# A change to a kernel

A Trainium2 kernel in Tile. Each change is traced through the code before it is run; then its result is given, and at the end why.

## The reference

~~~python
import math
import jax, jax.numpy as jnp
from jax import lax
import numpy as np
D_MODEL = 1024
BATCH = 1
SEQ = 1024
DEPTH = 1
PLE_DIM = 256
MIX_WIDTH = D_MODEL
POOL_WIDTH = MIX_WIDTH // 2
POOL_WINDOWS = (2, 4, 8, 16)
N_POOL_GROUPS = len(POOL_WINDOWS)
POOL_GROUP = POOL_WIDTH // N_POOL_GROUPS
HEAD_DIM = 64
ATTN_WIDTH = MIX_WIDTH - POOL_WIDTH
N_Q_HEADS = ATTN_WIDTH // HEAD_DIM
N_KV_HEADS = 2
GQA_GROUP = N_Q_HEADS // N_KV_HEADS
KV_WIDTH = N_KV_HEADS * HEAD_DIM
IN_WIDTH = POOL_WIDTH + ATTN_WIDTH + 2 * KV_WIDTH
WINDOW = 128
BLOCK = 128
D_FF = 4 * D_MODEL
LN_EPS = 1e-5
DEEPNORM_ALPHA = (2 * DEPTH) ** 0.25
DEEPNORM_BETA = (8 * DEPTH) ** -0.25
NEG_INF = -1e30
kernel_name = "hymba_pool_swa_deepnorm_layer"
def layer_norm(x, g, b):
    xf = x.astype(jnp.float32)
    mu = jnp.mean(xf, axis=-1, keepdims=True)
    xc = xf - mu
    var = jnp.mean(xc * xc, axis=-1, keepdims=True)
    y = xc * lax.rsqrt(var + LN_EPS) * g.astype(jnp.float32) + b.astype(jnp.float32)
    return y.astype(x.dtype)
def alibi_slopes(n_heads):
    h = jnp.arange(1, n_heads + 1, dtype=jnp.float32)
    return jnp.exp2(-8.0 * h / n_heads)
def pool_mixer(u, w_pool, pool_scale):
    B, S, _ = u.shape
    uf = u.astype(jnp.float32)
    cs = jnp.pad(jnp.cumsum(uf, axis=1), ((0, 0), (1, 0), (0, 0)))
    t = jnp.arange(S)
    outs = []
    for g, w in enumerate(POOL_WINDOWS):
        sl = slice(g * POOL_GROUP, (g + 1) * POOL_GROUP)
        c = cs[..., sl]
        lo = jnp.maximum(t + 1 - w, 0)
        win_sum = c[:, 1:] - c[:, lo]
        count = (t + 1 - lo).astype(jnp.float32)[None, :, None]
        outs.append(win_sum / count - uf[..., sl])
    d = jnp.stack(outs, axis=2).astype(u.dtype)
    y = jnp.einsum('bsgc,gcd->bsgd', d, w_pool).reshape(B, S, POOL_WIDTH)
    return y * pool_scale
def sliding_window_attention(q, k, v, sinks):
    B, S = q.shape[:2]
    nb = S // BLOCK
    qb = q.reshape(B, nb, BLOCK, N_KV_HEADS, GQA_GROUP, HEAD_DIM)
    def band(a):
        ab = a.reshape(B, nb, BLOCK, N_KV_HEADS, HEAD_DIM)
        prev = jnp.pad(ab, ((0, 0), (1, 0), (0, 0), (0, 0), (0, 0)))[:, :-1]
        return jnp.concatenate([prev, ab], axis=2)
    kb, vb = band(k), band(v)
    scale = 1.0 / math.sqrt(HEAD_DIM)
    scores = jnp.einsum('bnqkgd,bnjkd->bnkgqj', qb, kb).astype(jnp.float32) * scale
    qi = jnp.arange(BLOCK)
    kj = jnp.arange(2 * BLOCK)
    dist = (qi[:, None] + BLOCK - kj[None, :])
    in_band = (dist >= 0) & (dist < WINDOW)
    key_pos = jnp.arange(nb)[:, None] * BLOCK - BLOCK + kj[None, :]
    mask = in_band[None] & (key_pos >= 0)[:, None, :]
    slopes = alibi_slopes(N_Q_HEADS).reshape(N_KV_HEADS, GQA_GROUP)
    bias = -slopes[:, :, None, None] * dist.astype(jnp.float32)[None, None]
    scores = jnp.where(mask[None, :, None, None], scores + bias[None, None], NEG_INF)
    sink = sinks.astype(jnp.float32).reshape(1, 1, N_KV_HEADS, GQA_GROUP, 1, 1)
    m = jnp.maximum(jnp.max(scores, axis=-1, keepdims=True), sink)
    e = jnp.exp(scores - m)
    denom = jnp.sum(e, axis=-1, keepdims=True) + jnp.exp(sink - m)
    probs = (e / denom).astype(v.dtype)
    out = jnp.einsum('bnkgqj,bnjkd->bnqkgd', probs, vb)
    return out.reshape(B, S, ATTN_WIDTH)
def setup_inputs(seed: int = 0) -> dict:
    key = jax.random.key(seed)
    ks = jax.random.split(key, 16)
    f32 = jnp.float32
    def nrm(k, shape, std):
        return jax.random.normal(k, shape, f32) * std
    return {
        "x": nrm(ks[0], (BATCH, SEQ, D_MODEL), 1.0),
        "p": nrm(ks[1], (DEPTH, BATCH, SEQ, PLE_DIM), 1.0),
        "w_in": nrm(ks[2], (DEPTH, D_MODEL, IN_WIDTH), D_MODEL ** -0.5),
        "w_pool": nrm(ks[3], (DEPTH, N_POOL_GROUPS, POOL_GROUP, POOL_GROUP), POOL_GROUP ** -0.5),
        "pool_scale": 1.0 + nrm(ks[4], (DEPTH, POOL_WIDTH), 0.1),
        "attn_sinks": nrm(ks[5], (DEPTH, N_Q_HEADS), 0.5),
        "w_out": nrm(ks[6], (DEPTH, MIX_WIDTH, D_MODEL), MIX_WIDTH ** -0.5 * DEEPNORM_BETA),
        "ln1_g": 1.0 + nrm(ks[7], (DEPTH, D_MODEL), 0.05),
        "ln1_b": nrm(ks[8], (DEPTH, D_MODEL), 0.02),
        "w_ff1": nrm(ks[9], (DEPTH, D_MODEL, D_FF), D_MODEL ** -0.5),
        "w_ff2": nrm(ks[10], (DEPTH, D_FF, D_MODEL), D_FF ** -0.5 * DEEPNORM_BETA),
        "ln2_g": 1.0 + nrm(ks[11], (DEPTH, D_MODEL), 0.05),
        "ln2_b": nrm(ks[12], (DEPTH, D_MODEL), 0.02),
        "w_ple": nrm(ks[13], (DEPTH, PLE_DIM, D_MODEL), PLE_DIM ** -0.5),
        "w_ple_gate": nrm(ks[14], (DEPTH, D_MODEL, D_MODEL), D_MODEL ** -0.5),
        "b_ple_gate": nrm(ks[15], (DEPTH, D_MODEL), 0.02),
    }
def reference(x, p, w_in, w_pool, pool_scale, attn_sinks, w_out, ln1_g, ln1_b,
              w_ff1, w_ff2, ln2_g, ln2_b, w_ple, w_ple_gate, b_ple_gate):
    B, S, _ = x.shape
    h = x
    for i in range(DEPTH):
        z = h @ w_in[i]
        u_pool = z[..., :POOL_WIDTH]
        q = z[..., POOL_WIDTH:POOL_WIDTH + ATTN_WIDTH].reshape(B, S, N_Q_HEADS, HEAD_DIM)
        k = z[..., POOL_WIDTH + ATTN_WIDTH:POOL_WIDTH + ATTN_WIDTH + KV_WIDTH].reshape(B, S, N_KV_HEADS, HEAD_DIM)
        v = z[..., POOL_WIDTH + ATTN_WIDTH + KV_WIDTH:].reshape(B, S, N_KV_HEADS, HEAD_DIM)
        y_pool = pool_mixer(u_pool, w_pool[i], pool_scale[i])
        y_attn = sliding_window_attention(q, k, v, attn_sinks[i])
        mix = jnp.concatenate([y_pool, y_attn], axis=-1) @ w_out[i]
        h = layer_norm(DEEPNORM_ALPHA * h + mix, ln1_g[i], ln1_b[i])
        ff = jnp.square(jax.nn.relu(h @ w_ff1[i])) @ w_ff2[i]
        h = layer_norm(DEEPNORM_ALPHA * h + ff, ln2_g[i], ln2_b[i])
        gate = jax.nn.sigmoid(h @ w_ple_gate[i] + b_ple_gate[i])
        h = h + gate * (p[i] @ w_ple[i])
    return h
_drawn_inputs = setup_inputs
def setup_inputs(seed=0):
    import zlib
    import numpy as np
    out = dict(_drawn_inputs(seed))
    spreads = {}
    factors = {'attn_sinks': 8.0, 'ln1_b': 3.163, 'ln2_b': 3.22, 'b_ple_gate': 8.0}
    for name, (base, spread) in spreads.items():
        noise = np.random.default_rng([zlib.crc32(name.encode()), seed]).standard_normal(out[name].shape)
        drawn = base * np.exp(spread * noise) if base else spread * noise
        out[name] = __import__('jax').numpy.asarray(drawn.astype(out[name].dtype))
    for name, factor in factors.items():
        out[name] = (out[name] * factor).astype(out[name].dtype)
    return out
~~~

## The kernel

This version passes the check below.

~~~python
import concourse.bass as bass
import concourse.tile as tile
from concourse import mybir
from concourse.masks import make_identity
from concourse._compat import with_exitstack
from contextlib import ExitStack
F32 = mybir.dt.float32
F32R = mybir.dt.float32r
AF = mybir.ActivationFunctionType
ALU = mybir.AluOpType
P = 128
D = 1024
S = 1024
HALF = 512
NT = S // P
NK = D // P
DFF = 4096
NPAIR = DFF // P // 2
NQUAD = NPAIR // 2
NH = 8
HD = 64
LN_EPS = 1e-5
ALPHA = 2.0 ** 0.25
WINDOWS = (2, 4, 8, 16)
PAD = 16
SLOPES = [2.0 ** -(h + 1) for h in range(NH)]
FIRST = ((3, 0, 1), (0, 0, 2), (1, 0, 2), (2, 0, 2), (3, 1, 2), (0, 2, 4), (1, 2, 4), (3, 2, 4), (2, 2, 4), (0, 4, 8), (3, 4, 6), (1, 4, 8), (2, 4, 8), (3, 6, 8))
PRODUCTS = {
    1: (((0, 0, 1), (1, 1, 1)), ((0, 0, 1), (1, 1, 1)), ((0, 0, 1), (1, 1, 1))),
    2: (((1, 0, 1), (1, 1, 1)), ((0, 0, 1),), ((1, 0, 1), (1, 1, -1))),
    3: (((0, 0, 1),), ((0, 1, 1), (1, 1, -1)), ((0, 1, 1),)),
    4: (((1, 1, 1),), ((1, 0, 1), (0, 0, -1)), ((1, 0, 1),)),
    5: (((0, 0, 1), (0, 1, 1)), ((1, 1, 1),), ((0, 0, -1), (0, 1, 1))),
    6: (((1, 0, 1), (0, 0, -1)), ((0, 0, 1), (0, 1, 1)), ((1, 1, 1),)),
    7: (((0, 1, 1), (1, 1, -1)), ((1, 0, 1), (1, 1, 1)), ((0, 0, 1),)),
}
SEQUENCE = (1, 5, 4, 3, 7, 6, 2)
MERGE = {7: 4, 6: 3}
QORDER = (6, 7, 0, 1, 2, 3, 4, 5)
NKEEP = 2
STEPS = {
    "a11": ("11", "A", False),
    "s2": ("T2", "B", False),
    "s3": ("T3", "Y", False),
    "s1": ("T1", "Z", False),
    "a12": ("21", "A", True),
    "s4": ("22", "Z", True),
    "a22": ("T4", "Y", True),
}
BLOCK = {"a11": 0, "a12": 1, "a21": 2, "a22": 3}
NPRE = 8
PLAIN = 4
HALVES = (slice(0, HALF), slice(HALF, D))
NLAST = NPAIR - 4
AHEAD = 4
@with_exitstack
def layer(ctx, tc, xT, x, pT, w_in, w_pool, pscale, sinks, w_out, ln1, w1, w2, ln2, w_ple, w_gate, bgate, bias, rcount, out):
    nc = tc.nc
    PSUM = bass.MemoryType.PSUM
    cp = ctx.enter_context(tc.tile_pool(name="cp", bufs=1))
    sb = ctx.enter_context(tc.tile_pool(name="sb", bufs=1))
    uid = [0]
    def nm(s):
        uid[0] += 1
        return f"{s}_{uid[0]}"
    def big(shape, dt=F32R):
        return sb.tile(shape, dt, tag="c", bufs=6, name=nm("c"))
    def wt(shape, dt=F32R):
        return sb.tile(shape, dt, tag="w", bufs=2, name=nm("w"))
    def nat(shape, dt=F32):
        return sb.tile(shape, dt, tag="n", bufs=8, name=nm("n"))
    def stage(shape):
        return sb.tile(shape, F32, tag="st", bufs=2, name=nm("st"))
    def small(shape):
        return cp.tile(shape, F32, tag="sm", bufs=10, name=nm("sm"))
    def high(dst, src, scale=None):
        if scale is None:
            nc.scalar.copy(out=dst, in_=src)
        else:
            nc.scalar.mul(out=dst, in_=src, mul=scale)
    def low(eng, dst, src, hi):
        return eng.tensor_tensor(out=dst, in0=src, in1=hi.bitcast(F32), op=ALU.subtract)
    def load_split(dst_h, dst_l, src, shape, eng, st=None, queue=None):
        st = stage(shape) if st is None else st
        load = (queue or nc.sync).dma_start(out=st, in_=src)
        high(dst_h, st)
        low(eng, dst_l, st, dst_h)
        return load
    def mm3(o, ah, al, bh, bl, first, last, more=False):
        nc.tensor.matmul(o, ah, bh, start=first, stop=False, skip_group_check=more)
        nc.tensor.matmul(o, ah, bl, start=False, stop=False, skip_group_check=more)
        nc.tensor.matmul(o, al, bh, start=False, stop=last, skip_group_check=more)
    def add(o, a, b, op=ALU.add):
        nc.vector.tensor_tensor(out=o, in0=a, in1=b, op=op)
    ident = cp.tile([P, P], F32, name="ident")
    make_identity(nc, ident)
    mhalf = cp.tile([P, 1], F32, name="mhalf")
    nc.vector.memset(mhalf, -0.5)
    small([P, 16])
    cp.tile([P, 56], F32, name="pad0")
    nat([P, D])
    stage([P, D])
    wt([P, 2, NK, P])
    h_dram = [tc.dram_tile([P, D], F32, name=f"hd{n}") for n in range(NT)]
    t_dram = [tc.dram_tile([P, 4, 2 * P], F32, name=f"td{n}") for n in range(2 * NT)]
    s_dram = [tc.dram_tile([P, 2, HALF], F32, name=f"sd{q}") for q in range(NQUAD - NKEEP)]
    g_dram = {t: [tc.dram_tile([P, 2, HALF], F32, name=f"g{t}{i}") for i in range(2)] for t in ("T1", "T2", "T3", "T4")}
    f_dram = [tc.dram_tile([P, 2, 2, 2, HALF], F32, name=f"fd{q}") for q in range(NQUAD - NKEEP)]
    pa_ctx = ExitStack()
    pa = pa_ctx.enter_context(tc.tile_pool(name="pa", bufs=1))
    ps_ctx = ExitStack()
    ps = ps_ctx.enter_context(tc.tile_pool(name="ps", bufs=1, space=PSUM))
    def keep(shape, dt=F32R):
        return pa.tile(shape, dt, tag="k", bufs=3, name=nm("k"))
    def tmp(shape, dt=F32):
        return pa.tile(shape, dt, tag="tmp", bufs=1, name=nm("tmp"))
    def row(shape, dt=F32):
        return pa.tile(shape, dt, tag="h", bufs=6, name=nm("h"))
    wp = pa.tile([P, 2, 4, P], F32R, name="wp")
    tmp([P, 2, HALF])
    row([P, PAD + HALF])
    halo = pa.tile([P, 4, PAD], F32, name="halo")
    sink_sb = pa.tile([P, NH], F32, name="sink_sb")
    psc = pa.tile([P, 4], F32, name="psc")
    rc = pa.tile([P, PAD], F32, name="rc")
    nd = pa.tile([P, 2 * P], F32, name="nd")
    pa.tile([P, HALF], F32, tag="yl", bufs=1, name=nm("yl"))
    pa.tile([P, 64], F32, name="pad")
    keep([P, 2, 2, HALF])
    pa.tile([P, 2, 4, P], F32R, tag="pp", bufs=2, name=nm("pp"))
    def acc_ps():
        return ps.tile([P, HALF], F32, tag="mm", bufs=3, name=nm("mm"))
    def tr_ps():
        return ps.tile([P, 4, P], F32, tag="pt", bufs=2, name=nm("pt"))
    xs = [[big([P, 2, 4, HALF]) for _ in range(2)] for _ in range(2)]
    def load_x(t):
        for kp in range(4):
            d = xs[t][kp // 2][:, :, (kp % 2) * 2 : (kp % 2) * 2 + 2, :]
            load_split(d[:, 0], d[:, 1], xT[t, kp], None, nc.vector, nat([P, 2, HALF]))
    def z_mm(o, w, t, k):
        xk = xs[t][k // 4]
        mm3(o, w[:, 0, k, :], w[:, 1, k, :], xk[:, 0, k % 4, :], xk[:, 1, k % 4, :], k == 0, k == NK - 1)
    loads = []
    def z_tile(c, t, home=None):
        w = (home or wt)([P, 2, NK, P])
        loads.append(load_split(w[:, 0], w[:, 1], w_in[c], [P, NK, P], nc.vector))
        o = acc_ps()
        for k in range(NK):
            z_mm(o, w, t, k)
        return o
    def z_first():
        w = [wt([P, 2, NK, P]) for _ in range(2)] + [big([P, 2, NK, P])]
        raw = [stage([P, NK, P]) for _ in range(2)]
        xr = [nat([P, 2, HALF]) for _ in range(4)]
        raw.append(nat([P, NK, P]))
        def w_part(c, a, b):
            load_split(w[c][:, 0, a:b], w[c][:, 1, a:b], w_in[c, :, a:b], None, nc.vector, raw[c][:, a:b], nc.scalar if a == 0 else None)
        def x_part(a, b):
            d = xs[0][a // 4][:, :, a % 4 : a % 4 + b - a, :]
            load_split(d[:, 0], d[:, 1], xT[0, a // 2, :, a % 2 : a % 2 + b - a, :], None, nc.vector, xr[a // 2][:, a % 2 : a % 2 + b - a])
        for c, a, b in FIRST:
            if c < 3:
                w_part(c, a, b)
            else:
                x_part(a, b)
        os = [acc_ps() for _ in range(3)]
        for k in range(NK - 2):
            for c in range(3):
                z_mm(os[c], w[c], 0, k)
        for c in range(3):
            for k in range(NK - 2, NK):
                z_mm(os[c], w[c], 0, k)
        return os
    KH = [None] * 2
    def keys(t, o):
        KH[t] = keep([P, 2, 2, HALF])
        for g in range(2):
            r = slice(g * HD, (g + 1) * HD)
            high(KH[t][0:HD, 0, g, :], o[r, :])
            high(KH[t][HD:P, 0, g, :], o[r, :])
            low(nc.vector, KH[t][0:HD, 1, g, :], o[r, :], KH[t][0:HD, 0, g, :])
            low(nc.vector, KH[t][HD:P, 1, g, :], o[r, :], KH[t][HD:P, 0, g, :])
    VV = [None]
    def values(t, o):
        if t == 0:
            VV[0] = keep([P, NT, 2, 2, HD])
        vt = row([P, HALF])
        copied = nc.scalar.copy(out=vt, in_=o)
        pv = tr_ps()
        for b in range(4):
            nc.tensor.transpose(pv[:, b, :], vt[:, b * P : (b + 1) * P], ident)
        v4 = pv.rearrange("p b (g d) -> p b g d", g=2)
        dst = VV[0][:, 4 * t : 4 * t + 4]
        for g in range(2):
            high(dst[:, :, g, 0, :], v4[:, :, g, :])
            low(nc.vector, dst[:, :, g, 1, :], v4[:, :, g, :], dst[:, :, g, 0, :])
        return copied
    QQ = [[None] * 4 for _ in range(2)]
    def queries(t, half):
        for j in (2 * half, 2 * half + 1):
            o = first[2] if t == j == 0 else z_tile(2 + j, t, big if t == 0 and j == 1 else None)
            q = nat([P, 2, HALF], F32R)
            QQ[t][j] = q
            for i in range(2):
                r = slice(i * HD, (i + 1) * HD)
                sc = HD ** -0.5 / SLOPES[2 * j + i]
                high(q[0:HD, i, :], o[r, :], sc)
                nc.vector.scalar_tensor_tensor(
                    out=q[HD:P, i, :], in0=o[r, :], scalar=sc, in1=q[0:HD, i, :].bitcast(F32),
                    op0=ALU.mult, op1=ALU.subtract,
                )
    mixA = [None] * 2
    def attention(n):
        t, c = n // 4, (n % 4) * P
        yt = pa.tile([P, 4, P], F32, tag="y", bufs=2, name=nm("y"))
        lo = 0 if n else 1
        k0 = lo * P
        for g in range(2):
            e = pa.tile([P, 4, 2 * P + 1], F32, tag="e", bufs=2, name=nm("e"))
            st = small([P, 16])
            for j in range(2):
                s = ps.tile([P, 2, 2 * P], F32, tag="s", bufs=2, name=nm("s"))
                for i in range(2):
                    ql = QQ[t][2 * g + j][:, i, c : c + P]
                    if n % 4:
                        parts = [(slice(0, 2 * P), KH[t], c - P, 2 * P)]
                    elif n:
                        parts = [(slice(0, P), KH[t - 1], HALF - P, P), (slice(P, 2 * P), KH[t], c, P)]
                    else:
                        parts = [(slice(P, 2 * P), KH[t], c, P)]
                    for dst, kt, kk, kn in parts:
                        nc.tensor.matmul(s[:, i, dst], ql, kt[:, 0, g, kk : kk + kn], start=True, stop=False)
                        nc.tensor.matmul(s[:, i, dst], ql, kt[:, 1, g, kk : kk + kn], start=False, stop=True)
                for i in range(2):
                    h = 4 * g + 2 * j + i
                    nc.vector.tensor_tensor_reduce(
                        out=e[:, 2 * j + i, k0 : 2 * P], in0=s[:, i, k0 : 2 * P], in1=nd[:, k0 : 2 * P],
                        scale=-SLOPES[h], scalar=sink_sb[:, h : h + 1], op0=ALU.add, op1=ALU.min,
                        accum_out=st[:, 2 * j + i : 2 * j + i + 1],
                    )
            nc.gpsimd.tensor_copy(out=e[:, :, 2 * P], in_=sink_sb[:, 4 * g : 4 * g + 4])
            for i in range(4):
                nc.scalar.activation(
                    out=e[:, i, k0 : 2 * P + 1], in_=e[:, i, k0 : 2 * P + 1], func=AF.Exp,
                    bias=st[:, i : i + 1], scale=-1.0, accum_out=st[:, 8 + i : 9 + i],
                )
            nc.vector.reciprocal(out=st[:, 12:16], in_=st[:, 8:12])
            for i in range(4):
                nc.vector.tensor_scalar(
                    out=e[:, i, k0 : 2 * P], in0=e[:, i, k0 : 2 * P], scalar1=st[:, 12 + i : 13 + i], scalar2=None, op0=ALU.mult
                )
            av = ps.tile([P, HALF], F32, tag="av", bufs=1, name=nm("av"))
            for kb in range(lo, 2):
                pt = tr_ps()
                for i in range(4):
                    nc.tensor.transpose(pt[:, i, :], e[:, i, kb * P : (kb + 1) * P], ident)
                pp = pa.tile([P, 2, 4, P], F32R, tag="pp", bufs=2, name=nm("pp"))
                high(pp[:, 0], pt)
                low(nc.vector, pp[:, 1], pt, pp[:, 0])
                blk = n - 1 + kb
                nc.tensor.matmul(av, VV[0][:, blk, g], pp[:, 0], start=(kb == lo), stop=False)
                nc.tensor.matmul(av, VV[0][:, blk, g], pp[:, 1], start=False, stop=(kb == 1))
            yl = pa.tile([P, HALF], F32, tag="yl", bufs=1, name=nm("yl"))
            nc.scalar.copy(out=yl[0:HD], in_=av[HD:P, :])
            nc.vector.tensor_tensor(
                out=yt[g * HD : (g + 1) * HD].rearrange("p a b -> p (a b)"), in0=av[0:HD, :], in1=yl[0:HD], op=ALU.add
            )
        if n % 4 == 0:
            mixA[t] = big([P, 2, 4, HALF])
        m = mixA[t]
        high(m[:, 0, :, c : c + P], yt)
        low(nc.gpsimd, m[:, 1, :, c : c + P], yt, m[:, 0, :, c : c + P])
    mixP = [None] * 2
    nc.gpsimd.memset(halo, 0.0)
    steps = [(gi, t) for t in range(2) for gi in (3, 2, 1, 0)]
    ahead = []
    def pooling(n):
        for _ in range(n):
            while steps and len(ahead) < 2:
                gi, t = steps.pop(0)
                ahead.append((gi, t, z_tile(6 + gi, t)))
            pool_group(*ahead.pop(0))
    def pool_group(gi, t, o):
        win = WINDOWS[gi]
        u = row([P, PAD + HALF])
        nc.gpsimd.tensor_copy(out=u[:, 0:PAD], in_=halo[:, gi, :])
        nc.scalar.copy(out=u[:, PAD:], in_=o)
        if t == 0:
            nc.gpsimd.tensor_copy(out=halo[:, gi, :], in_=u[:, HALF : HALF + PAD])
        sums = [row([P, PAD + HALF]) for _ in range(2)]
        cur, a, side = 1, u, 0
        while cur < win:
            d0 = 2 * cur - 1
            b = sums[side]
            nc.gpsimd.tensor_tensor(out=b[:, d0:], in0=a[:, d0:], in1=a[:, d0 - cur : PAD + HALF - cur], op=ALU.add)
            a, side, cur = b, 1 - side, 2 * cur
        dd = sums[side][:, PAD:]
        nc.vector.scalar_tensor_tensor(
            out=dd, in0=a[:, PAD:], scalar=1.0 / win, in1=u[:, PAD:], op0=ALU.mult, op1=ALU.subtract
        )
        if t == 0:
            f = win - 1
            nc.gpsimd.tensor_tensor(out=dd[:, 0:f], in0=a[:, PAD : PAD + f], in1=rc[:, 0:f], op=ALU.mult)
            nc.gpsimd.tensor_tensor(out=dd[:, 0:f], in0=dd[:, 0:f], in1=u[:, PAD : PAD + f], op=ALU.subtract)
        dT = tmp([P, 2, HALF], F32R)
        high(dT[:, 0], dd)
        low(nc.vector, dT[:, 1], dd, dT[:, 0])
        y = acc_ps()
        mm3(y, wp[:, 0, gi, :], wp[:, 1, gi, :], dT[:, 0], dT[:, 1], True, True)
        if mixP[t] is None:
            mixP[t] = big([P, 2, 4, HALF])
        m = mixP[t]
        high(m[:, 0, gi, :], y, psc[:, gi : gi + 1])
        nc.vector.scalar_tensor_tensor(
            out=m[:, 1, gi, :], in0=y, scalar=psc[:, gi : gi + 1], in1=m[:, 0, gi, :].bitcast(F32),
            op0=ALU.mult, op1=ALU.subtract,
        )
    pz = tr_ps()
    for b in range(16):
        nc.tensor.transpose(pz[:, b % 4, :], ident, ident)
    first = z_first()
    keys(0, first[0])
    nc.sync.dma_start(out=sink_sb, in_=sinks.partition_broadcast(P))
    nc.vector.tensor_scalar(out=sink_sb, in0=sink_sb, scalar1=-1.0, scalar2=None, op0=ALU.mult)
    nc.sync.dma_start(out=psc, in_=pscale)
    nc.sync.dma_start(out=rc, in_=rcount.partition_broadcast(P))
    nc.sync.dma_start(out=nd, in_=bias)
    copied = values(0, first[1])
    hn = [None] * NT
    def layer_norm(y, gb, root=False):
        st = small([P, 2, 6])
        for i in range(2):
            nc.vector.bn_stats(out=st[:, i, :], in_=y[:, i * HALF : (i + 1) * HALF])
        mv = small([P, 8])
        nc.vector.bn_aggr(out=mv[:, 0:2], in_=st.rearrange("p a b -> p (a b)"))
        v, r0, e, r, m = (mv[:, i : i + 1] for i in range(2, 7))
        nc.vector.tensor_scalar(out=v, in0=mv[:, 1:2], scalar1=LN_EPS, scalar2=None, op0=ALU.add)
        if root:
            nc.vector.reciprocal(out=r0, in_=v)
            nc.scalar.activation(out=r0, in_=r0, func=AF.Sqrt)
        else:
            nc.gpsimd.tensor_tensor(out=r0, in0=v, in1=mhalf, op=ALU.pow)
        nc.vector.scalar_tensor_tensor(out=e, in0=r0, scalar=v, in1=r0, op0=ALU.mult, op1=ALU.mult)
        nc.vector.tensor_scalar(out=e, in0=e, scalar1=-0.5, scalar2=1.5, op0=ALU.mult, op1=ALU.add)
        nc.vector.tensor_tensor(out=r, in0=r0, in1=e, op=ALU.mult)
        nc.vector.tensor_scalar(out=m, in0=mv[:, 0:1], scalar1=-1.0, scalar2=None, op0=ALU.mult)
        nc.scalar.activation(out=y, in_=y, func=AF.Identity, bias=m, scale=1.0)
        nc.vector.scalar_tensor_tensor(out=y, in0=y, scalar=r, in1=gb[0], op0=ALU.mult, op1=ALU.mult)
        add(y, y, gb[1])
    def flip(y, b, t, d):
        b4 = b.rearrange("p (q k c) -> p q k c", q=4, k=NK)
        nc.vector.transpose(out=b4, in_=y.rearrange("p (k q r) -> p q k r", k=NK, q=4))
        nc.sync.dma_start(out=d, in_=b.rearrange("p (q e) -> p q e", q=4))
        for q in range(4):
            nc.sync.dma_start(
                out=t[32 * q : 32 * q + 32].rearrange("r (R e) -> r R e", R=4),
                in_=d[:, q].rearrange("(R r) e -> r R e", R=4),
            )
        return t.rearrange("p (R k c) -> p R k c", R=4, k=NK)
    def tr_av():
        return ps.tile([P, 4, P], F32, tag="av", bufs=1, name=nm("av"))
    def transposed(y, j, pt):
        for k in range(4):
            kt = 4 * j + k
            nc.tensor.transpose(pt[:, k, :], y[:, kt * P : (kt + 1) * P], ident)
        return pt
    def out_load(dst, dh, kk, st, eng):
        load_split(dst[:, 0], dst[:, 1], w_out[dh, kk], None, eng, st)
    def out_mm(o, n, k, w):
        m = (mixP if k < 4 else mixA)[n // 4]
        c = (n % 4) * P
        mm3(o, m[:, 0, k % 4, c : c + P], m[:, 1, k % 4, c : c + P], w[:, 0, k % 2, :], w[:, 1, k % 2, :], k == 0, k == NK - 1)
    def residual(n, dh, o):
        v = hn[n][:, dh * HALF : (dh + 1) * HALF]
        nc.vector.scalar_tensor_tensor(out=v, in0=v, scalar=ALPHA, in1=o, op0=ALU.mult, op1=ALU.add)
    def out_left(t, staging, eng, room=None):
        blocks = range(4 * t, 4 * t + 4)
        os = [acc_ps() for _ in range(3)]
        os.append(ps.tile([P, HALF], F32, tag="s", bufs=2, name=nm("s")))
        for k in range(NK):
            if k % 2 == 0:
                w = room[:, k // 2 - 2] if room is not None and k > 3 else wt([P, 2, 2, HALF])
                out_load(w, 0, k // 2, staging(), eng)
            for n in blocks:
                out_mm(os[n % 4], n, k, w)
        return os
    def residual_load(t):
        for n in range(4 * t, 4 * t + 4):
            hn[n] = nat([P, D])
            nc.sync.dma_start(out=hn[n], in_=x[n * P : (n + 1) * P, :])
    def residual_left(t, os):
        for n in range(4 * t, 4 * t + 4):
            residual(n, 0, os[n % 4])
    wo = []
    def out_right(n):
        o = acc_ps()
        for k in range(NK):
            out_mm(o, n, k, wo[k // 4][:, k // 2 % 2])
        residual(n, 1, o)
    queries(0, 0)
    load_x(1)
    with tc.issue_after(copied.ins):
        queries(0, 1)
    attention(0)
    queries(1, 0)
    attention(1)
    load_split(wp[:, 0], wp[:, 1], w_pool, [P, 4, P], nc.gpsimd)
    keys(1, z_tile(0, 1))
    attention(2)
    queries(1, 1)
    pooling(1)
    attention(3)
    values(1, z_tile(1, 1))
    pooling(1)
    attention(4)
    pooling(2)
    attention(5)
    pooling(2)
    attention(6)
    pooling(2)
    left = out_left(0, lambda: stage([P, 2, HALF]), nc.vector)
    with tc.issue_after(loads[-1].ins):
        residual_load(0)
    attention(7)
    residual_left(0, left)
    pa_ctx.close()
    p1 = ctx.enter_context(tc.tile_pool(name="p1", bufs=1, reuse_waits="tile"))
    def temp(shape=(P, HALF)):
        return p1.tile(list(shape), F32, tag="t", bufs=6, name=nm("t"))
    def part(shape=(P, 2, 4, P), dt=F32R):
        return p1.tile(list(shape), dt, tag="ws", bufs=6, name=nm("ws"))
    def wide(tag, shape, dt):
        return p1.tile(shape, dt, tag=tag, bufs=1, name=nm(tag))
    X = {}
    def block(name, i, c):
        return X[name][:, i, :, c * P : (c + 1) * P].bitcast(F32)
    def split_to(name, c, src, eng):
        cs = slice(c * P, (c + 1) * P)
        dh = X[name][:, 0, :, cs]
        high(dh, src)
        return low(eng, X[name][:, 1, :, cs], src, dh)
    def norm1(n):
        t, c = n // 4, n % 4
        layer_norm(hn[n], gb1)
        a = transposed(hn[n], 0, tr_ps())
        b = transposed(hn[n], 1, tr_av())
        nc.scalar.mul(out=hn[n], in_=hn[n], mul=ALPHA)
        nc.scalar.dma_start(out=h_dram[n], in_=hn[n])
        if t == 0:
            if c < 3:
                nc.scalar.copy(out=pre[:, 4 + c].rearrange("p (k t) -> p k t", k=4), in_=a)
            split_to("11", c, a, nc.vector)
            split_to("21", c, b, nc.vector)
        else:
            r12, t1, t2 = temp((P, 4, P)), temp((P, 4, P)), nat([P, 4, P])
            nc.scalar.copy(out=r12, in_=a)
            if c < 3:
                add(t1, a, pre[:, 4 + c].rearrange("p (k t) -> p k t", k=4), ALU.subtract)
            else:
                for i in range(2):
                    add(t1, t1 if i else a, block("11", i, c), ALU.subtract)
            add(t2, b, t1, ALU.subtract)
            split_to("22", c, b, nc.vector)
            add(r12, b, r12, ALU.subtract)
            split_to("T1", c, t1, nc.vector)
            split_to("T2", c, t2, nc.vector)
            diff[c] = t2, split_to("T3", c, r12, nc.vector)
    diff = {}
    def last_sum(c):
        t2 = diff[c][0]
        for i in range(2):
            add(t2, block("21", i, c), t2, ALU.add if i else ALU.subtract)
        split_to("T4", c, t2, nc.vector)
    lows = []
    def w_split(src):
        s = part()
        high(s[:, 0], src)
        lows.append(low(nc.vector, s[:, 1], src, s[:, 0]))
        return s
    def prod(o, s, name, more=False):
        xb = X[name]
        for k in range(4):
            mm3(o, s[:, 0, k, :], s[:, 1, k, :], xb[:, 0, k, :], xb[:, 1, k, :], k == 0 and not more, k == 3, more)
    def relu2(dst, src):
        nc.scalar.activation(out=dst, in_=src, func=AF.Relu)
        nc.scalar.activation(out=dst, in_=dst, func=AF.Square)
    def early(p):
        r = part(dt=F32) if p < 2 else wt([P, 2, 4, P], F32)
        nc.sync.dma_start(out=r, in_=w1[p, :, 0:2])
        s = [w_split(r[:, i]) for i in range(2)]
        o = acc_ps()
        prod(o, s[0], "11")
        nc.scalar.copy(out=pre[:, p], in_=o)
        def rest():
            prod(o, s[1], "21", True)
            v = temp()
            relu2(v, o)
            nc.gpsimd.dma_start(out=f_dram[p // 2][:, 0, 0, p % 2], in_=v)
        return rest
    for j in range(2):
        w = big([P, 2, 2, 2, HALF])
        for i in range(2):
            out_load(w[:, i], 1, 2 * j + i, stage([P, 2, HALF]), nc.vector)
        wo.append(w)
    gb1 = [stage([P, D]) for _ in range(2)]
    for j in range(2):
        nc.sync.dma_start(out=gb1[j], in_=ln1[j].partition_broadcast(P))
    for n in range(4):
        out_right(n)
    X["11"], X["21"] = (big([P, 2, 4, HALF]) for _ in range(2))
    pre = wide("pre", [P, NPRE, HALF], F32)
    os = out_left(1, lambda: nat([P, 2, HALF]), nc.vector, wide("x7", [P, 2, 2, 2, HALF], F32R))
    residual_load(1)
    for n in range(4):
        norm1(n)
    residual_left(1, os)
    for n in range(4, NT):
        out_right(n)
    X["22"] = wide("x7", [P, 2, 4, HALF], F32R)
    for name in ("T1", "T2", "T3", "T4"):
        X[name] = big([P, 2, 4, HALF])
    rest = early(0)
    for p in range(1, NPRE + 1):
        if p % 2 and p // 2 < 4:
            norm1(4 + p // 2)
        after = early(p) if p < NPRE else None
        rest()
        rest = after
    ps_ctx.close()
    pf = ctx.enter_context(tc.tile_pool(name="pf", bufs=1, space=PSUM, reuse_waits="tile"))
    def bank(shape=(P, HALF)):
        return pf.tile(list(shape), F32, tag="f", bufs=8, name=nm("f"))
    raws, sums = {}, {}
    def source(p, name):
        first = p >= NLAST and name in ("a11", "a12")
        if (p, first) not in raws:
            r = raws[p, first] = wt([P, 2 if first else 4, 4, P], F32)
            nc.sync.dma_start(out=r, in_=w1[p, :, 0:2] if first else w1[p])
        r = raws[p, first]
        if name in BLOCK:
            return r[:, BLOCK[name]]
        if name == "s2":
            sums[p] = stage([P, 2, 4, P])
            add(sums[p][:, 0], r[:, 2], r[:, 3])
            add(sums[p][:, 1], sums[p][:, 0], r[:, 0], ALU.subtract)
        elif name == "s3":
            add(r[:, 2], r[:, 0], r[:, 2], ALU.subtract)
            return r[:, 2]
        elif name == "s4":
            add(sums[p][:, 1], r[:, 1], sums[p][:, 1], ALU.subtract)
        return sums[p][:, 0 if name == "s1" else 1]
    FF = {}
    def hidden_block(p, m, n, make):
        key = (p // 2, m, n)
        if key not in FF:
            FF[key] = nat([P, 2, HALF])
        dst = FF[key][:, p % 2, :]
        make(dst)
        if p % 2 and p // 2 < NQUAD - NKEEP:
            nc.gpsimd.dma_start(out=f_dram[p // 2][:, m, n], in_=FF[key])
            if n == 1:
                made.append(key)
                if len(made) % 2 == 0:
                    late.append(lambda q=p // 2: hidden_sum(q))
    made, late, sums_a = [], [], {}
    def weight_sums(k):
        r = [part((P, 2, HALF), F32) for _ in range(2)]
        for i in range(2):
            nc.sync.dma_start(out=r[i], in_=w_gate[(4 * i + k) * P : (4 * i + k + 1) * P, :].rearrange("p (h c) -> p h c", h=2))
        add(r[0][:, 0], r[0][:, 1], r[0][:, 0], ALU.subtract)
        add(r[0][:, 1], r[1][:, 1], r[0][:, 1], ALU.subtract)
        add(r[1][:, 1], r[1][:, 1], r[0][:, 0], ALU.subtract)
        add(r[1][:, 0], r[1][:, 0], r[1][:, 1], ALU.subtract)
        for name, i, h in (("T1", 0, 0), ("T3", 0, 1), ("T2", 1, 1), ("T4", 1, 0)):
            nc.sync.dma_start(out=g_dram[name][k // 2][:, k % 2], in_=r[i][:, h])
    def hidden_sum(q):
        v = FF[q, 0, 1]
        add(v, v, FF[q, 1, 1])
        nc.gpsimd.dma_start(out=s_dram[q], in_=v)
    B, U = {}, {}
    def square_sum(u, o):
        def make(dst):
            add(dst, u, o)
            relu2(dst, dst)
        return make
    def square_sum_v(u, o):
        def make(dst):
            add(dst, u, o)
            nc.vector.scalar_tensor_tensor(out=dst, in0=dst, scalar=0.0, in1=dst, op0=ALU.max, op1=ALU.mult)
        return make
    def finish(p, name):
        if name == "a11":
            U[p, 1] = temp()
            nc.scalar.copy(out=U[p, 1], in_=B[p, "A"])
        elif name == "s2":
            U[p, 2] = temp()
            add(U[p, 2], pre[:, p] if p < NPRE else U[p, 1], B[p, "B"])
        elif name == "s3":
            U[p, 3] = temp()
            add(U[p, 3], U[p, 2], B[p, "Y"])
        elif name == "s1":
            hidden_block(p, 1, 1, square_sum(U[p, 3], B[p, "Z"]))
        elif name == "a12":
            hidden_block(p, 0, 0, lambda dst: relu2(dst, B[p, "A"]))
        elif name == "a22":
            hidden_block(p, 1, 0, square_sum(U[p, 2], B[p, "Y"]))
        else:
            hidden_block(p, 0, 1, square_sum_v(U[p, 2], B[p, "Z"]))
    firsts = ("a11", "a12")
    others = [name for name in STEPS if name not in firsts]
    order = []
    order += [(p, name) for p in range(2) for name in others[:-1]] + [(p, others[-1]) for p in range(2)]
    for p in range(2, NLAST):
        order += [(p, name) for name in STEPS if p >= NPRE or name not in firsts]
    for p in (NLAST, NLAST + 2):
        order += [(p + j, name) for name in firsts for j in range(2)]
    order += [(p, name) for p in (NLAST, NLAST + 1) for name in others]
    order += [(p, name) for name in others for p in (NLAST + 2, NLAST + 3)]
    def incoming(shape=(P, 2, HALF)):
        return part(shape, F32)
    units = [(i, q) for i in SEQUENCE for q in QORDER]
    blocks, operands = {}, {}
    def fetch(u):
        i, q = units[u]
        tb = PRODUCTS[i][1]
        first = begin[:, u] if u < 4 else incoming()
        nc.sync.dma_start(out=first, in_=w2[q, tb[0][0], tb[0][1]])
        blocks[u] = [first]
        if len(tb) == 2:
            src = w2[q, tb[1][0], tb[1][1]]
            if tb[1][2] == 1:
                nc.gpsimd.dma_start(out=first, in_=src, accum_op=ALU.add)
            else:
                second = incoming()
                nc.sync.dma_start(out=second, in_=src)
                blocks[u].append(second)
    def fetch_sum(u):
        i, q = units[u]
        if i == 2 and q < NQUAD - NKEEP:
            sums_a[u] = stage([P, 2, HALF])
            nc.sync.dma_start(out=sums_a[u], in_=s_dram[q])
    ready = {}
    for i in range(len(order) + AHEAD):
        if i == order.index((NLAST, "a11")):
            begin = wide("pre", [P, 4, 2, HALF], F32)
            for u in range(4):
                fetch(u)
        if i < len(order):
            with tc.issue_after((diff[3][1] if i == AHEAD else lows[-1]).ins):
                ready[i] = w_split(source(*order[i]))
        if i < AHEAD:
            continue
        p, name = order[i - AHEAD]
        xb, where, more = STEPS[name]
        if not more:
            B[p, where] = bank()
        prod(B[p, where], ready.pop(i - AHEAD), xb, more)
        if late and p % 2 == 0 and name == "s3":
            late.pop(0)()
        if 6 <= p < 10 and name == "s1":
            weight_sums(p - 6)
        finish(p, name)
        if i - AHEAD < 4:
            with tc.issue_after(diff[3][1].ins):
                last_sum(i - AHEAD)
    hidden = {}
    def hid(q, t, k):
        return hidden[q][:, k, t] if q in hidden else FF[q, k, t]
    SIGN = {1: ALU.add, -1: ALU.subtract}
    right = wide("x7", [P, 2, 2, 2, HALF], F32R)
    def split2(s, src):
        high(s[:, 0], src)
        lows.append(low(nc.vector, s[:, 1], src, s[:, 0]))
        return s
    def prepare(u):
        i, q = units[u]
        ta = PRODUCTS[i][0]
        a = hid(q, *ta[0][:2])
        if u in sums_a:
            a = sums_a.pop(u)
        elif len(ta) == 2:
            sa = stage([P, 2, HALF])
            add(sa, a, hid(q, *ta[1][:2]), SIGN[ta[1][2]])
            a = sa
        b = blocks[u]
        if len(b) == 2:
            add(b[0], b[0], b[1], ALU.subtract)
        operands[u] = split2(wt([P, 2, 2, HALF]), a), split2(right[:, u % 2], b[0])
    def multiply(u, banks):
        i, q = units[u]
        a, b = operands.pop(u)
        first, last, more = q == QORDER[0], q == QORDER[-1], i in MERGE
        for r in range(2):
            for c in range(4):
                cs = slice(c * P, (c + 1) * P)
                mm3(banks[c], a[:, 0, r, cs], a[:, 1, r, cs], b[:, 0, r, :], b[:, 1, r, :], first and r == 0 and not more, last and r == 1, more)
    acc = []
    def gather(i, c, bk):
        copies = {}
        for t, dh, sign in PRODUCTS[i][2]:
            n, cs = 4 * t + c, slice(dh * HALF, (dh + 1) * HALF)
            if n < len(acc):
                add(acc[n][:, cs], acc[n][:, cs], bk, SIGN[sign])
                continue
            if sign not in copies:
                copies[sign] = temp()
                high(copies[sign], bk, None if sign == 1 else -1.0)
            nc.gpsimd.dma_start(out=h_dram[n][:, cs], in_=copies[sign], accum_op=ALU.add)
    gates = {}
    def gate_load(j):
        if j == 0:
            gates["b"] = nat([P, D])
            nc.sync.dma_start(out=gates["b"], in_=bgate.partition_broadcast(P))
        w = gates[j] = big([P, 2, 2, D] if j > 3 else [P, 2, 4, HALF])
        if j > 3:
            for k in range(2):
                load_split(w[:, 0, k], w[:, 1, k], (w_ple, pT)[j - 4][k * P : (k + 1) * P, :], None, nc.vector, incoming((P, D)))
        else:
            for i in range(2):
                ks = slice(2 * i, 2 * i + 2)
                load_split(w[:, 0, ks], w[:, 1, ks], gate_rows(4 * (j % 2) + 2 * i, 2, HALVES[j // 2]), None, nc.vector, incoming())
    def gate_rows(k, n, cs):
        return w_gate[k * P : (k + n) * P, cs].rearrange("(k p) c -> p k c", p=P)
    flipped = {}
    def gate_flip(n):
        flipped[n] = flip(acc[n], nat([P, D]), nat([P, D]), t_dram[NT + n])
    def gate_in(n):
        h2 = [part((P, NK, P)) for _ in range(2)]
        dh, dl = (h.rearrange("p k (R c) -> p R k c", R=4) for h in h2)
        src = flipped.pop(n)
        high(dh, src)
        low(nc.vector, dl, src, dh)
        return h2
    def norm2(n):
        layer_norm(acc[n], gb2, n < 4)
    def residual_back(count):
        for n in range(len(acc), len(acc) + count):
            acc.append(nat([P, D]))
            nc.sync.dma_start(out=acc[n], in_=h_dram[n])
    prepare(0)
    banks_of, pending = {}, []
    for u, (i, q) in enumerate(units):
        k = QORDER.index(q)
        if u < NQUAD - NKEEP:
            hidden[u] = big([P, 2, 2, 2, HALF], F32)
            nc.sync.dma_start(out=hidden[u], in_=f_dram[u])
        if u == 4:
            quarter = wide("pre", [P, 4, D], F32)
            for n in range(4):
                acc.append(quarter[:, n])
                nc.sync.dma_start(out=acc[n], in_=h_dram[n])
        if i == 5 and k == 2:
            residual_back(2)
        if 4 <= u + 3 < len(units):
            fetch(u + 3)
        if u + 2 < len(units):
            fetch_sum(u + 2)
        if u + 1 < len(units):
            prepare(u + 1)
        if k == 0:
            banks_of[i] = banks_of[MERGE[i]] if i in MERGE else [bank() for _ in range(4)]
        if i == 2 and k == 7:
            h2s = [gate_in(0)]
            gate_flip(1)
        multiply(u, banks_of[i])
        if i != 2 or k >= 5:
            for _ in range(2 if i == 2 else 1):
                if pending:
                    with tc.issue_after(lows[-1].ins):
                        pending.pop(0)()
        if k == 7:
            pending += [lambda c=c, i=i: gather(i, c, banks_of[i][c]) for c in range(4)]
        if i == 6:
            if k == 0:
                gb2 = [incoming((P, D)) for _ in range(2)]
                for j in range(2):
                    nc.sync.dma_start(out=gb2[j], in_=ln2[j].partition_broadcast(P))
            if k in (3, 6):
                norm2(k // 3 - 1)
        if i == 2:
            if k in (1, 4):
                norm2(2 + k // 3)
            if k == 2:
                residual_back(2)
            if k >= 2:
                gate_load(k - 2)
            if k == 4:
                gate_flip(0)
    for piece in pending:
        piece()
    b3, wl, pTs = gates["b"], gates[4], gates[5]
    W = {"11": gates[0], "21": gates[1], "12": gates[2], "22": gates[3]}
    def ple(n, cs):
        o = bank()[:, 0 : cs.stop - cs.start]
        for k in range(2):
            pk = pTs[:, :, k, n * P : (n + 1) * P]
            mm3(o, pk[:, 0], pk[:, 1], wl[:, 0, k, cs], wl[:, 1, k, cs], k == 0, k == 1)
        return o
    def close(n, cs, sg, pl):
        nc.scalar.activation(out=sg, in_=sg, func=AF.Sigmoid)
        nc.vector.tensor_tensor(out=sg, in0=sg, in1=pl, op=ALU.mult)
        nc.vector.tensor_tensor(out=sg, in0=sg, in1=acc[n][:, cs], op=ALU.add)
        nc.sync.dma_start(out=out[n * P : (n + 1) * P, cs], in_=sg)
    def gate(h2, i):
        o = bank()
        for k in range(NK):
            w = W["12"[k // 4] + "12"[i]]
            mm3(o, h2[0][:, k, :], h2[1][:, k, :], w[:, 0, k % 4], w[:, 1, k % 4], k == 0, k == NK - 1)
        return o
    def plain(n):
        h2 = h2s[n]
        def result(i, gt, pl):
            sg = temp()
            add(sg, b3[:, HALVES[i]], gt)
            close(n, HALVES[i], sg, pl)
        if n == 0:
            gts = [gate(h2, i) for i in range(2)]
            for i in range(2):
                result(i, gts[i], ple(n, HALVES[i]))
        else:
            for i in (0, 1) if n < PLAIN - 1 else (1, 0):
                pl = ple(n, HALVES[i])
                result(i, gate(h2, i), pl)
    def split_k(name, ks, src):
        dst = W[name]
        if isinstance(dst, list):
            dst, ks = dst[ks.start // 2], slice(ks.start % 2, ks.start % 2 + ks.stop - ks.start)
        high(dst[:, 0, ks], src)
        low(nc.vector, dst[:, 1, ks], src, dst[:, 0, ks])
    def sum_load(name, i, st=None):
        r = incoming()
        nc.sync.dma_start(out=r, in_=g_dram[name][i])
        split_k(name, slice(2 * i, 2 * i + 2), r)
    def turned(f, i):
        return f[:, :, 4 * i : 4 * i + 4, :]
    def token_sums(n):
        f = [flipped.pop(n), flipped.pop(n + 1)]
        s = part((P, 2, HALF), F32).rearrange("p s (R k c) -> p s R k c", R=4, k=4)
        s1, s2, s3 = s[:, 0], s[:, 1], turned(f[1], 0)
        add(s1, turned(f[1], 0), turned(f[1], 1))
        add(s2, s1, turned(f[0], 0), ALU.subtract)
        add(s3, turned(f[0], 0), turned(f[1], 0), ALU.subtract)
        return f, s1, s2, s3
    def tokens(src):
        s = part()
        d = s.rearrange("p h k (R c) -> p h R k c", R=4)
        high(d[:, 0], src)
        low(nc.vector, d[:, 1], src, d[:, 0])
        return s
    def gate_prod(o, s, name, more=False, cs=slice(0, HALF)):
        o = o[:, 0 : cs.stop - cs.start]
        for k in range(4):
            w, j = (W[name], k) if not isinstance(W[name], list) else (W[name][k // 2], k % 2)
            mm3(o, s[:, 0, k, :], s[:, 1, k, :], w[:, 0, j, cs], w[:, 1, j, cs], k == 0 and not more, k == 3, more)
    def pair(n):
        f, s1, s2, s3 = sums_of.pop(n)
        left, right_ = HALVES
        parts = 2 if n == NT - 2 else 1
        pieces = [slice(i * HALF // parts, (i + 1) * HALF // parts) for i in range(parts)]
        a = tokens(turned(f[0], 0))
        b = tokens(s2)
        A, u, ur, u4 = bank(), temp(), temp(), temp()
        gate_prod(A, a, "11")
        nc.scalar.copy(out=u, in_=A)
        c = tokens(s1)
        Bk = bank()
        gate_prod(Bk, b, "T2")
        add(u, u, Bk)
        add(ur, u, b3[:, right_])
        add(u, u, b3[:, left])
        d = tokens(turned(f[0], 1))
        add(s2, turned(f[0], 1), s2, ALU.subtract)
        Z = bank()
        gate_prod(Z, c, "T1")
        add(u4, ur, Z)
        if n == PLAIN:
            W["T3"] = big([P, 2, 4, HALF])
            for i in range(2):
                sum_load("T3", i)
        e = tokens(s3)
        p11 = ple(n, left)
        gate_prod(A, d, "21", True)
        v = temp()
        add(v, b3[:, left], A)
        close(n, left, v, p11)
        if n == PLAIN:
            W["T4"] = wide("pre", [P, 2, 4, HALF], F32R)
            for i in range(2):
                sum_load("T4", i)
        g = tokens(s2)
        Y = [bank() for _ in pieces]
        for y, cs in zip(Y, pieces):
            gate_prod(y, e, "T3", False, cs)
        p22 = ple(n + 1, right_)
        for y, cs in zip(Y, pieces):
            add(u4[:, cs], u4[:, cs], y[:, 0 : cs.stop - cs.start])
        close(n + 1, right_, u4, p22)
        h = tokens(turned(f[1], 1))
        p12 = ple(n, right_)
        gate_prod(Z, g, "22", True)
        add(ur, ur, Z)
        close(n, right_, ur, p12)
        for y, cs in zip(Y, pieces):
            p21 = ple(n + 1, cs) if cs.stop < HALF or n < NT - 2 else None
            gate_prod(y, h, "T4", True, cs)
            add(u[:, cs], u[:, cs], y[:, 0 : cs.stop - cs.start])
            close(n + 1, cs, u[:, cs], p21 if p21 is not None else ple(n + 1, cs))
    sums_of = {}
    for n in range(4, NT):
        norm2(n)
    for n in range(PLAIN):
        if n + 1 < PLAIN:
            h2s.append(gate_in(n + 1))
        if n + 2 < NT:
            gate_flip(n + 2)
        plain(n)
        if n == 2:
            W["T2"] = [wt([P, 2, 2, HALF]) for _ in range(2)]
            W["T1"] = wide("x7", [P, 2, 4, HALF], F32R)
            for name in ("T2", "T1"):
                for i in range(2):
                    sum_load(name, i)
    sums_of[PLAIN] = token_sums(PLAIN)
    for n in range(PLAIN, NT, 2):
        if n + 2 < NT:
            for i in range(2):
                gate_flip(n + 2 + i)
        pair(n)
        if n + 2 < NT:
            sums_of[n + 2] = token_sums(n + 2)
_NAMES = ["xT", "x", "pT", "w_in", "w_pool", "pscale", "sinks", "w_out", "ln1", "w1", "w2", "ln2", "w_ple", "w_gate", "bgate", "bias", "rcount"]
def _layout(x, p, w_in, w_pool, pool_scale, attn_sinks, w_out, ln1_g, ln1_b, w_ff1, w_ff2, ln2_g, ln2_b, w_ple, w_ple_gate, b_ple_gate):
    import numpy as np
    x, p, w_in, w_pool, w_out, w_ff1, w_ff2, w_ple, w_ple_gate = (np.asarray(a) for a in (x, p, w_in, w_pool, w_out, w_ff1, w_ff2, w_ple, w_ple_gate))
    xT = x[0].T.reshape(4, 2, P, 2, HALF).transpose(3, 0, 2, 1, 4)
    win = w_in[0].reshape(NK, P, 10, P).transpose(2, 1, 0, 3)[[8, 9, 4, 5, 6, 7, 0, 1, 2, 3]]
    wpool = w_pool[0].transpose(1, 0, 2)
    psc = np.asarray(pool_scale)[0].reshape(4, P).T
    rows = np.concatenate([np.arange(512)] + [512 + h * HD + np.arange(HD) for i in range(4) for h in (i, 4 + i)])
    wo = w_out[0][rows].reshape(4, 2, P, 2, HALF).transpose(3, 0, 2, 1, 4)
    w1 = w_ff1[0].reshape(2, 4, P, NPAIR, 2, P).transpose(3, 2, 4, 0, 1, 5).reshape(NPAIR, P, 4, 4, P)
    w2 = w_ff2[0].reshape(NQUAD, 2, 2, P, 2, HALF).transpose(0, 2, 4, 3, 1, 5)
    dist = np.arange(P)[:, None] + P - np.arange(2 * P)[None, :]
    band = (dist >= 0) & (dist < P)
    bias = np.where(band, -dist, -1e33).astype(np.float32)
    rcount = (1.0 / np.arange(1, PAD + 1)).astype(np.float32)
    return {
        "xT": xT, "x": x[0], "pT": p[0, 0].T, "w_in": win, "w_pool": wpool, "pscale": psc, "sinks": np.asarray(attn_sinks)[0],
        "w_out": wo, "ln1": np.stack([np.asarray(ln1_g)[0], np.asarray(ln1_b)[0]]), "w1": w1, "w2": w2,
        "ln2": np.stack([np.asarray(ln2_g)[0], np.asarray(ln2_b)[0]]), "w_ple": w_ple[0], "w_gate": w_ple_gate[0],
        "bgate": np.asarray(b_ple_gate)[0], "bias": bias, "rcount": rcount,
    }
def kernel(**inputs):
    import numpy as np
    import concourse.bacc as bacc
    from concourse.bass_utils import run_bass_kernel_spmd
    nc = bacc.Bacc("TRN2", target_bir_lowering=False, num_devices=1, dynamic_dma_scratch_size=1024)
    arrays, args = {}, []
    laid = _layout(**inputs)
    for name in _NAMES:
        a = np.ascontiguousarray(laid[name])
        arrays[f"in_{name}"] = a
        args.append(nc.dram_tensor(f"in_{name}", a.shape, mybir.dt.from_np(a.dtype), kind="ExternalInput").ap())
    out = nc.dram_tensor("out_0", (S, D), F32, kind="ExternalOutput").ap()
    with tile.TileContext(nc, schedule_with_timeline_sim=True) as tc:
        layer(tc, *args, out)
    r = run_bass_kernel_spmd(nc, [arrays], core_ids=[0])
    return r.results[0]["out_0"].reshape(1, S, D)
~~~

## The check

Each version is built for the chip and then run in the instruction-level simulator with its race detector on. The run must end, and the outputs must be finite and agree with the reference within bounds. A version can fail by a data race, a semaphore race, a deadlock, NaN or inf, wrong values, a read of memory that it has not written, or a refusal by the build. The simulator fills memory that was never written with NaN and refuses most reads of bytes that still belong to an earlier tile. Tile gives a tile its slot at its first write; tiles of one tag take their slots in the order in which the code first writes them, while other ready work may be reordered; a deadlock over slots is found when the kernel is built.

## Change 1, to the kernel above

~~~diff
--- before.py
+++ after.py
@@ -563,10 +563,12 @@
                 if len(made) % 2 == 0:
                     late.append(lambda q=p // 2: hidden_sum(q))
     made, late, sums_a = [], [], {}
-    def weight_sums(k):
+    def weight_rows(k):
         r = [part((P, 2, HALF), F32) for _ in range(2)]
         for i in range(2):
             nc.sync.dma_start(out=r[i], in_=w_gate[(4 * i + k) * P : (4 * i + k + 1) * P, :].rearrange("p (h c) -> p h c", h=2))
+        return r
+    def weight_sums(k, r):
         add(r[0][:, 0], r[0][:, 1], r[0][:, 0], ALU.subtract)
         add(r[0][:, 1], r[1][:, 1], r[0][:, 1], ALU.subtract)
         add(r[1][:, 1], r[1][:, 1], r[0][:, 0], ALU.subtract)
@@ -655,21 +657,23 @@
         if not more:
             B[p, where] = bank()
         prod(B[p, where], ready.pop(i - AHEAD), xb, more)
-        if late and p % 2 == 0 and name == "s3":
+        if late and p % 2 == 0 and name == "s4":
             late.pop(0)()
-        if 6 <= p < 10 and name == "s1":
-            weight_sums(p - 6)
+        if 6 <= p < 10 and name == "s2":
+            rows = weight_rows(p - 6)
+        if 6 <= p < 10 and name == "a22":
+            weight_sums(p - 6, rows)
         finish(p, name)
         if i - AHEAD < 4:
             with tc.issue_after(diff[3][1].ins):
                 last_sum(i - AHEAD)
-    hidden = {}
+    hidden, highs = {}, []
     def hid(q, t, k):
         return hidden[q][:, k, t] if q in hidden else FF[q, k, t]
     SIGN = {1: ALU.add, -1: ALU.subtract}
     right = wide("x7", [P, 2, 2, 2, HALF], F32R)
     def split2(s, src):
-        high(s[:, 0], src)
+        highs.append(nc.scalar.copy(out=s[:, 0], in_=src))
         lows.append(low(nc.vector, s[:, 1], src, s[:, 0]))
         return s
     def prepare(u):
@@ -783,7 +787,8 @@
             if k == 2:
                 residual_back(2)
             if k >= 2:
-                gate_load(k - 2)
+                with tc.issue_after(highs[-1].ins), tc.issue_after(lows[-1].ins):
+                    gate_load(k - 2)
             if k == 4:
                 gate_flip(0)
     for piece in pending:
~~~

### Trace

1. Hunks in order.
- `weight_sums` is split. `weight_rows(k)` allocates two `part` tiles (tag "ws", 6 slots) and starts the two sync loads. `weight_sums(k, r)` does the four adds and four stores to `g_dram`.
- Loop: `late.pop(0)()` moves from step s3 to s4 (tag "n", 8 slots, and `s_dram`). Rows are loaded at s2 and summed at a22, formerly both at s1.
- `highs` is a new list. `split2` records its scalar copy there, the same instruction `high` issued.
- `gate_load` goes under two `issue_after` blocks, one on a ScalarE instruction and one on a VectorE instruction.
- No shape, space total, PSUM bank or tile size changes.

2. Pairing of `rows`. Can one p overwrite `rows` before the sums of another read it? For p from 2 to NLAST-1 = 11, `order` is built one p at a time. At p=6 and 7 the steps are s2, s3, s1, s4, a22, because a11 and a12 are skipped below NPRE=8. At p=8 and 9 they are a11, s2, s3, s1, a12, s4, a22. So p=6 loads at s2 and sums at a22 before p=7 reaches s2, and likewise up to p=9. Indices are p-6 = 0, 1, 2, 3, and each call writes `g_dram[name][k // 2][:, k % 2]`, so all four quarters are filled once. Each add reads rows that the same k's DMAs wrote, which Tile orders.

3. Do the longer-held rows starve "ws"? Number the p=6 steps s2=0, s3=1, s1=2, s4=3, a22=4. When the loop handles step 0, `w_split` has written tiles 0 to 4: five slots. r0 takes the sixth. r1 waits for tile 0, released by `prod` of step 0, which needs only tile 0, an X block and a bank. Tile 5 then waits for tile 1, released by `prod` of s3, and so on.
With two slots held, four remain. Tile 8 waits for tile 4, read by `prod` of a22. That product is traced after tile 8's split, but does not depend on it: its weights are tile 4, and its bank Y waits only for the add in `finish(6, "s3")`. `weight_sums` needs only the two row loads, so the rows free themselves.

4. Middle trip p=8: s2=0, s3=1, s1=2, a12=3, s4=4, a22=5. Tiles 0 to 4 stand before r0 and r1. Tile 5 needs tile 1 released, and tile 9 needs tile 5 released by a22's own product. The rows of p=9 come after p=8's sums in the code and need slots that products or earlier stores release. The last trip, p=9, is the same, and `fetch(0..3)` at p=12 puts its blocks into `begin`, tag "pre", not "ws". What the hold costs is look-ahead: w_split runs three or four products ahead instead of five. No tile written earlier waits for one written later.

5. Does `issue_after(lows[-1].ins)` around `w_split` close a cycle with the sums? Its edges run from a new VectorE instruction to an earlier low split, and the sums carry no edge. None of these edges points forward.

6. Moving `late.pop`. Are all six sums still made, and made after their inputs? `made` gets (q,1,1) at odd p's s1 and (q,0,1) at odd p's s4. The lambda is appended inside `finish` at odd p's s4. The next even s4 pops it: q=0 at p=2, q=1 at p=4, q=2 at p=6, q=3 at p=8, q=4 at p=10, q=5 at p=12. At p=0 the list is empty. Six appended, six popped. Both halves of `FF` are written before. The in-place `add(v, v, FF[q, 1, 1])` follows the `f_dram` store that reads v, an ordering Tile tracks.

7. Slots of tag "n" with the later pop. At p=2, quad 0 holds (1,1) and (0,1), with (1,0) until its store. Quad 1's (1,1) is written at s1, before the pop: at most four. At p=8, quad 3 holds at most three, and (4,1,1) and (4,0,0) precede the pop: five.
The last case is quad 5. Before p=12's s4 come (6,0,0) and (7,0,0) from the a12 steps, then (6,1,1) at s1. With quad 5's four at most, that is seven of eight. The pop precedes `finish` at s4, which allocates (6,0,1). Afterwards quads 6 and 7 need exactly eight, after quad 5's releases, which depend only on already traced stores and one add. No cycle follows. `fetch_sum` reads `s_dram` only in product 2, long after the stores.

8. Legality and values of `split2`. `nc.scalar.copy(out=s[:, 0], in_=src)` is the body of `high` with no scale. Its return has `.ins`, as `copied.ins` shows. `highs` is created before `split2` and `prepare(0)` fills it before the first `gate_load`.

9. The edges on `gate_load`. At i=2, k=2, u=50: `prepare(51)` has run, so `highs[-1]` and `lows[-1]` are its split into `right[:, 1]`. That split waits for `multiply(49)`, which read the same half. Does `multiply(49)` or `prepare(51)` need anything from `gate_load(0)`? Its operands came from `fetch(49)` and `prepare(49)`. Product 2's banks are those released by the gathers of product 7, popped at k=0..3 of product 6. Neither leans on gates.

10. "ws" around gate loads. gb2 holds two of six. At u=50, blocks 51, 52 and 53 hold three; the gate's first staging tile takes the last. The second waits for block 51, released by `prepare(51)`, the very split the edges name. `fetch(54)`, traced next, waits for further releases: block 52 goes by `prepare(52)`, the gate staging by its own split after `prepare(51)`. The gate loads' DMAs on sync get no edge from the two `issue_after` blocks, and tiles of one tag keep the code order of their first writes in any case.
At k=7, u=55, there is no u+1; the edges name `prepare(55)`, traced a trip earlier. `gate_in(0)` takes two "ws" tiles before `gate_load(5)`, and its splits carry no edge.

11. The destination of the gate splits. `gates[0]` needs a "c" slot from the six `hidden` tiles. For product 2 with q below 6, `prepare` takes `sums_a`, and `a = hid(...)` is only an access pattern. So the hidden tiles end with product 6's preparations, before u=50. The edge does not delay those releases.

12. Two `issue_after` blocks nested: one names ScalarE, the other VectorE. The edges are NoSync, from a later instruction to an earlier one on its own engine. They change queue position; data waits still come from tile accesses. How nesting is stored is not in the printed lines. If only the inner one held, ordering would be looser but data dependencies would remain.

13. Weighing. No fault was met: loads precede sums, all six late sums run, and slots release without forward dependence. The riskiest change is the two "ws" rows held from s2 to a22. It is closed by `prod(B[p, where], ready.pop(i - AHEAD), xb, more)`, which always consumes a tile written before the rows or ahead of the blocked one. The remaining doubt is the builder's handling of nested edges. The forecast is a pass.

Verdict before the run: it passes the check (chance of passing: 90 in 100).

### Result

The version passed the check.

## Why change 1 passed

A near version produced NaN or inf:

~~~text
NonfiniteError: sd4_103 has 131072 nan elements, 100%
~~~

From that version to this one:

~~~diff
--- before.py
+++ after.py
@@ -658,5 +658,5 @@
             B[p, where] = bank()
         prod(B[p, where], ready.pop(i - AHEAD), xb, more)
-        if late and p % 2 == 0 and name == "a12":
+        if late and p % 2 == 0 and name == "s4":
             late.pop(0)()
         if 6 <= p < 10 and name == "s2":
~~~

One place that is easy to break is the moved pop, because it needs a step name that occurs often enough. `hidden_block` appends a lambda once per quad below `NQUAD - NKEEP`, so six, and `late.pop(0)()` removes one per visit. With `name == "s4"`, the even p values 2, 4, 6, 8, 10 and 12 each pop one, in order, so all six `s_dram` tiles are written before `fetch_sum` loads them.

The near version tested `"a12"`. In `order`, the line `if p >= NPRE or name not in firsts` drops that step for p from 2 to 7, since NPRE is 8. Of the even p, only 8, 10, 12 and 14 reach it: four pops, for q = 0 to 3. Quads 4 and 5 stay in `late`, so `s_dram[4]` and `s_dram[5]` are never stored. Product 2 takes q in `QORDER`, where 4 comes before 5, so tile `sd4` is the first unwritten one loaded. Its 128 × 2 × 512 = 131072 elements are the 131072 NaNs, 100%, of the message.

The counts come from the code; NaN in unwritten memory is the stated behaviour of the simulator.

On a chip. No chip run of this version is shown, and a pass in the simulator leaves that open.

The trace in hindsight. The forecast was right. Step 6 decided it: it recounted the six appends and the pops at p = 2, 4, 6, 8, 10 and 12, which is the count that the near version misses. Step 13 ranked the two held "ws" rows above this pop as the riskiest change; the near run shows the pop to be a place where a small edit fails.

Step 12 rested on builder lines that are not printed, the nesting of `issue_after`. The pass settles that the build accepts the nested blocks and that no slot deadlock over "ws" or "n" arises in this version; it does not show how the two edges are stored.

To carry over. When a change moves a queue pop to another step of a list that omits some steps for part of its range, count the appends and the pops over the whole list, and check that each deferred store is made before its tile is loaded.
